# A change to a kernel

A Trainium2 kernel in raw Bass. Each change is traced through the code before it is run; then its result is given, and at the end why.

## The inputs

From the reference program:

~~~python
D_MODEL = 2048
BATCH = 1
SEQ = 256
DEPTH = 2
CHUNK = 64
Q_BLOCK = 128
N_MIXERS = 2
N_MLA_LAYERS = (DEPTH + 1) // 2
N_FOX_LAYERS = DEPTH // 2
MLA_HEADS = 16
MLA_Q_LORA = 512
MLA_KV_LORA = 512
MLA_NOPE_DIM = 128
MLA_ROPE_DIM = 64
MLA_V_DIM = 128
ROPE_THETA = 10000.0
FOX_HEADS = 16
FOX_HEAD_DIM = D_MODEL // FOX_HEADS
D_FF = -(-8 * D_MODEL // (3 * 256)) * 256
DEEPNORM_ALPHA = (2 * DEPTH) ** 0.25
DEEPNORM_BETA = (8 * DEPTH) ** -0.25
LN_EPS = 1e-5
RMS_EPS = 1e-6
kernel_name = "hybrid_mla_fox_deepnorm_adaln_trunk"
~~~

The reference program's inputs, by name, type and shape:

~~~text
x: float32 [1, 256, 2048]
c: float32 [1, 2048]
positions: int32 [1, 256]
ada_w: float32 [2, 2048, 12288]
ada_b: float32 [2, 12288]
ln1_g: float32 [2, 2048]
ln1_b: float32 [2, 2048]
ln2_g: float32 [2, 2048]
ln2_b: float32 [2, 2048]
ffn_w1: float32 [2, 2048, 5632]
ffn_w3: float32 [2, 2048, 5632]
ffn_w2: float32 [2, 5632, 2048]
mla_w_down: float32 [1, 2048, 1088]
mla_q_norm: float32 [1, 512]
mla_w_uq: float32 [1, 512, 3072]
mla_kv_norm: float32 [1, 512]
mla_w_uk: float32 [1, 512, 2048]
mla_w_uv: float32 [1, 512, 2048]
mla_w_o: float32 [1, 2048, 2048]
fox_w_in: float32 [1, 2048, 6160]
fox_b_f: float32 [1, 16]
fox_w_o: float32 [1, 2048, 2048]
~~~

## The kernel

This version passes the check below. Parts that the changes do not touch are left out, as marked.

~~~python
from contextlib import ExitStack
import numpy as np
import concourse.bass as bass
from concourse import mybir
F32 = mybir.dt.float32
F32R = mybir.dt.float32r
I32 = mybir.dt.int32
ALU = mybir.AluOpType
ACT = mybir.ActivationFunctionType
P = 128
D = 2048
S = 256
T = S // P
KC = D // P
# ... lines 15 to 18 left out
LORA = 512
LC = LORA // P
ROPE = 64
RH = ROPE // 2
QH = DH + ROPE
ROPE_THETA = 10000.0
D_FF = -(-8 * D // (3 * 256)) * 256
# ... lines 26 to 33 left out
NB = 512
UC = 2
UNIT = UC * NB
RING = 5
DMA_SCRATCH = 2048
MODS = 6
SH_A, SC_A, G_A, SH_F, SC_F, G_F = range(MODS)
FF_PASSES = [6, 5]
assert sum(FF_PASSES) * NB == D_FF
U_CHUNKS = max(FF_PASSES) * NB // P
GROUPS = 4
# ... lines 45 to 48 left out
MLA_GROUP = 2 * 2 + 2 + 2
FOX_GROUP = 3 * KC // UC
PROJ = (GROUPS * MLA_GROUP, GROUPS * FOX_GROUP)
GROUP_UNITS = (MLA_GROUP, FOX_GROUP)
TICKS = H + 3
PAIRS = KC // UC
# ... lines 55 to 57 left out
STASH = END - RING
OUT_PIECES = 4
ON_PE = 3
HOLD = 6
# ... lines 62 to 69 stand in the diff
             + [(0, q, c) for c in range(KC) for q in (SC_F, SH_F)]
             + [(l, q, c) for l, q in ((0, G_F), (1, SC_A), (1, SH_A),
                                       (1, G_A), (1, SC_F), (1, SH_F), (1, G_F)) for c in range(KC)])
LATE_C = KC - 2 * UC
# ... lines 74 to 78 left out
def ada_slots():
    slots = []
# ... lines 81 to 103 left out
        self.unit = self.pe = self.block = self.turn = self.turn_act = self.step = self.ada = 0
# ... lines 105 to 121 left out
U_BLOCKS = sum(FF_PASSES)
LAST_U = RING
FOX_BLOCK = 4 * GROUPS + 4 + 2 * U_BLOCKS - 1 + 4 * len(FF_PASSES)
def two_pi_parts():
    left, parts = 2 * np.pi, []
    for _ in range(4):
# ... lines 128 to 132 left out
def trunk(nc, A, rows, u_store, qk_store, out):
# ... lines 134 to 136 left out
    at = [base]
    def place_at(name, shape, dt, offset):
        return nc.alloc_sbuf_tensor_at(name, shape, dt, offset=offset)
    def new(name, shape, dt=F32):
# ... lines 141 to 143 left out
    KB = 1024
    a0 = at[0]
    hT_hi = new("hT_hi", [P, KC, S], F32R)
    hT_lo = new("hT_lo", [P, KC, S], F32R)
# ... lines 148 to 178 left out
    sums = place_at("sums", [P, T, NB], F32, b0 + 44 * KB)
# ... lines 180 to 192 left out
    silu_all = place_at("silu", [P, T, NB], F32, c0)
    u = place_at("u", [P, T, NB], F32, c0 + 4 * KB)
    u_squares = place_at("u_squares", [P, T, NB], F32, c0 + 8 * KB)
    u_rows = place_at("u_rows", [P, T, QUADS, P], F32, c0 + 12 * KB)
    xa = new("xa", [P, T, D])
# ... lines 198 to 203 stand in the diff
    d0 = at[0]
    tmp = new("tmp", [P, 2, NB])
    rope_t = place_at("rope_t", [P, 4, T * HG * RH], F32, d0)
    ident = new("ident", [P, P])
# ... lines 208 to 220 left out
    spare = new("spare", [P, 1])
# ... lines 222 to 270 left out
    def u_chunks(tile, n, i):
        first = 4 * (i - n * FF_PASSES[0])
# ... lines 273 to 277 left out
    with ExitStack() as ctx:
        ps = ctx.enter_context(nc.psum_tensor("ps", [P, 8, NB], F32))
        def sem(name):
            return ctx.enter_context(nc.semaphore(name))
        c_in = sem("c_in")
        cols_in = sem("cols_in")
        small_in = sem("small_in")
        x_in = sem("x_in")
        down_in = [sem(f"down_in{i}") for i in range(DOWN_SLOTS)]
        ada_in = [sem(f"ada_in{i}") for i in range(11)]
# ... lines 288 to 294 stand in the diff
        c_active = sem("c_active")
        ones_ready = sem("ones_ready")
        c_spread = sem("c_spread")
        c_ready = sem("c_ready")
        lat_ready = sem("lat_ready")
        bias_ready = sem("bias_ready")
        ada_done = sem("ada_done")
# ... lines 302 to 306 left out
        hi_ready = sem("hi_ready")
        lo_ready = sem("lo_ready")
        units_used = sem("units_used")
# ... lines 310 to 356 left out
        u_flipped = sem("u_flipped")
# ... lines 358 to 365 left out
        out_ready = sem("out_ready")
        diag_ready = sem("diag_ready")
        centred = sem("centred")
# ... lines 369 to 374 stand in the diff
        narrow = PROJ[0] + 4 * PAIRS + 3 * D_FF // P * 4 // UC + PAIRS
        def f_weights(slot):
            return whi[:, slot, 0:2 * KC * H].rearrange("p (c a n) -> p c a n", c=KC, a=2)
        def flat(tile):
            return tile[:, :, :].rearrange("p c s -> p (c s)")
        def split_hi(n):
# ... lines 381 to 386 stand in the diff
            return QB if layer == 0 and k % MLA_GROUP < 4 else NB
        @block.sync
        def _(sp):
            pl = Place()
            sp.dma_start(c_bc[0:1, :], A["c"]).then_inc(c_in, 16)
            sp.dma_start(cols[:, :], A["cols"]).then_inc(cols_in, 16)
            sp.dma_start(xa[:, :, :], x_d).then_inc(x_in, 16)
            for c in range(KC):
                if c >= DOWN_SLOTS:
                    sp.wait_ge(down_used, c - DOWN_SLOTS + 1)
                if c == KC - 1:
                    sp.wait_ge(ada_in[ADA_SLOT[ADA_HEAD - 3]], 16 * ada_loads(ADA_HEAD - 3))
# ... lines 399 to 408 stand in the diff
                for j, name in enumerate(names):
                    sp.dma_start(ln_bc[:, j, :], A[name][layer].partition_broadcast(P)
                                 ).then_inc(ln_in, 16)
            def qk_out(g, which):
                b = FOX_BLOCK + 3 * g + which
                sp.wait_ge(pair_read[b % 2], pair_uses(b + 1, b % 2))
                if g > 0 and which == 0:
                    sp.wait_ge(q_moved, 16 * QUADS * T * g)
                if g > 0 and which == 1:
                    sp.wait_ge(k_moved[(g - 1) % 2], 16 * QUADS * T * ((g - 1) // 2 + 1))
# ... lines 419 to 421 left out
            def q_back(g):
                sp.wait_ge(qk_stored, 16 * (2 * g + 1))
                if g > 0:
                    sp.wait_ge(q_by_head, g)
# ... lines 426 to 430 left out
            def k_back(g):
                sp.wait_ge(qk_stored, 16 * (2 * g + 2))
                if g >= 2:
                    sp.wait_ge(scored, H + (g - 1) * HG)
# ... lines 435 to 451 left out
            def u_out(l, i):
                b = l * U_BLOCKS + i
                sp.wait_ge(u_flipped, b + 1)
                sp.wait_ge(u_low_ready, b)
                sp.dma_start(u_store[b % 2].rearrange("q x t a s -> (q x) (t a s)"),
                             squares_of(l, i)[:, :, :].rearrange("p t n -> p (t n)")
                             ).then_inc(u_stored, 16)
            def u_back(l, i):
                b = l * U_BLOCKS + i
                sp.wait_ge(u_stored, 16 * (b + 1))
                for a in range(QUADS):
                    for t in range(T):
# ... lines 464 to 473 stand in the diff
                                for j in range(SPLIT):
                                    load(A[name][l, at + j])
                            for j in range(SPLIT, PAIRS):
                                for name, at in beside:
                                    load(A[name][l, at + j])
# ... lines 479 to 500 left out
            sp.wait_ge(ada_in[ADA_SLOT[ADA_HEAD - 2]], 16 * ada_loads(ADA_HEAD - 2))
# ... lines 502 to 526 left out
            for t in range(T):
                for n in range(OUT_PIECES - (ON_PE if t == T - 1 else 0)):
                    sp.wait_ge(out_ready, t * OUT_PIECES + n + 1)
                    sp.dma_start(out_d[:, t, n * NB:(n + 1) * NB], xa[:, t, n * NB:(n + 1) * NB]
                                 ).then_inc(out_done, 16)
            sp.wait_ge(out_done, 16 * T * OUT_PIECES)
        @block.gpsimd
        def _(pool):
            def load_ada(n):
                l, q, c = ADA_ORDER[n]
                if ada_slot_free(n):
                    pool.wait_ge(ada_done, ada_slot_free(n))
                if ADA_SLOT[n] >= 9:
                    pool.wait_ge(units_used, PROJ[0])
                elif ADA_SLOT[n] >= 7 and not ada_slot_free(n):
                    pool.wait_ge(down_used, KC)
                if n == ADA_HEAD - 1:
                    w = ada_buffer(n)
                    pool.dma_start(w[:, 0:D // 2], A["ada_w"][l, q, c, :, 0:D // 2]).then_inc(ada_first_half, 16)
                    pool.dma_start(w[:, D // 2:D], A["ada_w"][l, q, c, :, D // 2:D]).then_inc(ada_other_half, 16)
                else:
                    pool.dma_start(ada_buffer(n), A["ada_w"][l, q, c]).then_inc(ada_in[ADA_SLOT[n]], 16)
# ... lines 549 to 562 left out
            for o in (0, 2 * P):
                nc.gpsimd.memset(mla_mask[0:CHUNK, o + CHUNK:o + P], MASKED).then_inc(consts, 1)
                nc.gpsimd.affine_select(out=fox_mask[:, o:o + P], in_=fox_mask[:, o:o + P],
                                        compare_op=ALU.is_ge, fill=MASKED, base=0,
# ... lines 567 to 572 stand in the diff
            def widths():
                for layer in range(LAYERS):
                    for k in range(PROJ[layer]):
                        yield UC * unit_width(layer, k)
                        if layer == 1 and k == PAIRS - 1:
# ... lines 578 to 599 stand in the diff
                    split()
            def units(n):
                for _ in range(n):
                    pl.pe += 1
                    ahead()
# ... lines 605 to 607 left out
            def evict(dst, scale=1.0):
                act.wait_ge(units_used, pl.pe)
# ... lines 610 to 642 left out
            def u_high(l, n, i):
                b = l * U_BLOCKS + i
                act.wait_ge(u_moved[b % 2], 16 * QUADS * T * (b // 2 + 1))
                nc.scalar.activation(u_chunks(uT_hi, n, i), by_chunk(l, i), ACT.Copy).then_inc(u_high_ready, 1)
# ... lines 647 to 701 left out
            def norm_out():
# ... lines 703 to 711 left out
                nc.scalar.activation(diag, ident[:, :], ACT.Copy, scale=rstd[:, 1:2]).then_inc(diag_ready, 1)
# ... lines 713 to 719 left out
            def proj_done(layer, k):
# ... lines 721 to 733 left out
                if layer == 1 and r % PAIRS == PAIRS - 1:
                    if r // PAIRS < 2:
                        pl.block += 1
                    if r // PAIRS == 1:
# ... lines 738 to 740 left out
                        nc.scalar.activation(fox_qT[:, g % 2, :, :].rearrange("p c (q s) -> p c q s", s=QUAD),
                                             q_rows[:, :, :, :].rearrange("p t q (c s) -> p c (t q) s", s=QUAD),
                                             ACT.Copy).then_inc(q_by_head, 1)
# ... lines 744 to 748 left out
            def gate_out(layer, q):
                act.wait_ge(gate_squared, pl.gate)
                by_quad = rows[pl.gate].rearrange("(c a s) -> a c s", c=KC, s=QUAD)
                for a in range(QUADS):
                    act.dma_start(by_quad[a], gate_squares[a * QUAD + KC:(a + 1) * QUAD, :]).then_inc(gate_row, 16)
                pl.gate += 1
# ... lines 755 to 757 left out
            def attention(layer):
                rotary = layer == 0
                done = [GROUP_UNITS[layer]]
# ... lines 761 to 778 left out
                def o_high(i):
# ... lines 780 to 785 left out
                    if layer == 0 and i == H // 2:
                        act.wait_ge(ada_done, ada_last(7))
                    nc.scalar.activation(o_chunk(layer, i)[0], src, ACT.Copy).then_inc(o_hi, 1)
                for i in range(TICKS):
# ... lines 790 to 838 left out
                    if i == H:
                        act.wait_ge(ada_done, ada_last(2))
                        gate_in()
                if rotary:
                    o_copy(H - 1)
                o_high(H - 1)
                gap(gaps[3])
# ... lines 846 to 856 stand in the diff
                            for t in range(T):
                                ins = nc.scalar.activation(silu[:, t, :], ps[:, 2 * THIRD + t, :], ACT.Silu)
                            ins.then_inc(third_silu, 1)
                            units(PAIRS)
                            act.wait_ge(ada_done, max(ada_last(9), ada_last(10)))
# ... lines 862 to 868 left out
                        act.wait_ge(units_used, pl.pe)
                        pair = pl.block % 2
                        act.wait_ge(pair_read[1 - pair], pair_uses(pl.block, 1 - pair))
                        for t in range(T):
                            ins = nc.scalar.activation(silu[:, t, :], ps[:, 2 * pair + t, :], ACT.Silu)
# ... lines 874 to 880 stand in the diff
                    units(LAST_U)
                    u_high(l, n, first + nb - 1)
                    if n == 0:
                        gate_in()
                    units(4 * 4 * nb // UC - LAST_U - ends(l) * (n == len(FF_PASSES) - 1))
                    pl.block += 4
                    first += nb
            act.dma_start(pos_i[:, :], A["pos"]).then_inc(small_in, 16)
            act.dma_start(inv[:, :], A["inv_freq"].partition_broadcast(P)).then_inc(small_in, 16)
            act.dma_start(bf[:, :], A["fox_b_f"][0].partition_broadcast(P)).then_inc(small_in, 16)
            act.wait_ge(eps_ready, 2)
            act.wait_ge(c_in, 16)
            nc.scalar.activation(c_bc[0:1, :], c_bc[0:1, :], ACT.Silu).then_inc(c_active, 1)
            act.wait_ge(c_spread, D // NB)
# ... lines 895 to 902 left out
            for c in range(KC):
# ... lines 904 to 906 left out
                act.wait_ge(ada_done, 2 * c + 2)
# ... lines 908 to 910 left out
            def lat_copy(which):
                act.wait_ge(lat_ready, which + 1)
                nc.scalar.activation(lat[:, which, 0, :], ps[:, 2 * which, :], ACT.Copy).then_inc(lat_act, 1)
            def lat_squares(which):
                act.wait_ge(lat_dve, which + 1)
# ... lines 916 to 957 left out
            act.wait_ge(units_used, narrow + 1)
            nc.scalar.activation(f_row[:, :], ps[0:2 * H, 6, 0:S], ACT.Copy).then_inc(f_done, 1)
# ... lines 960 to 972 left out
            ffn(1)
            norm_out()
            assert pl.unit == len(width)
# ... lines 976 to 982 stand in the diff
            def own():
                dve.wait_ge(dve_step, pl.step)
            def chain(ins):
                mark(ins)
                own()
            def split():
                s = pl.unit % RING
                n = KC * H if pl.unit == narrow else UNIT
                if pl.unit < PROJ[0]:
                    n = UC * unit_width(0, pl.unit)
# ... lines 993 to 1004 stand in the diff
            def ahead():
                while pl.unit < min(pl.pe + RING, total):
                    split()
            def units(n):
                for _ in range(n):
                    pl.pe += 1
                    ahead()
            def ada(n=1):
                for _ in range(n):
# ... lines 1014 to 1018 left out
                    if pl.ada == ADA_HEAD - 1:
# ... lines 1020 to 1025 left out
                        nc.vector.tensor_tensor_reduce(w[:, D // 2:D], w[:, D // 2:D], c_bc[:, D // 2:D], 1.0,
                                                       mod[:, q, c:c + 1], ALU.mult, ALU.add,
                                                       mod[:, q, c:c + 1]).then_inc(ada_done, 1)
                        pl.ada += 1
                        continue
                    dve.wait_ge(ada_in[ADA_SLOT[pl.ada]], 16 * ada_loads(pl.ada))
                    nc.vector.tensor_tensor_reduce(w, w, c_bc[:, :], 1.0, adab_col[:, q, c:c + 1],
                                                   ALU.mult, ALU.add, mod[:, q, c:c + 1]
                                                   ).then_inc(ada_done, 1)
                    pl.ada += 1
                    if c == KC - 1 and (l, q - l * MODS) in ((0, G_F), (1, G_A), (1, G_F)):
                        dve.wait_ge(ada_done, pl.ada)
                        k = 2 * l + (q - l * MODS == G_F)
                        if k > 1:
                            dve.wait_ge(gate_row, 16 * (1 + QUADS * (k - 1)))
# ... lines 1041 to 1050 stand in the diff
                o = slice(first * S, (first + UC) * S)
                src = tmp[:, pl.turn % 2, :]
                chain(nc.vector.tensor_copy(flat(hT_hi)[:, o], src))
                nc.vector.tensor_tensor(flat(hT_lo)[:, o], src, flat(hT_hi)[:, o].bitcast(F32),
                                        ALU.subtract).then_inc(turned_out, 1)
                pl.turn += 1
                pl.turn_act += 1
            def half_affine(t, first, half):
# ... lines 1059 to 1064 left out
                hi, lo = (x[:, c:c + UC, t * P:(t + 1) * P] for x in (hT_hi, hT_lo))
# ... lines 1066 to 1075 left out
            def flip(l, i, made):
                b = l * U_BLOCKS + i
                if b >= 1:
                    dve.wait_ge(u_moved[(b - 1) % 2], 16 * QUADS * T * ((b - 1) // 2 + 1))
                dve.wait_ge(pair_read[1 - pl.block % 2], pair_uses(pl.block, 1 - pl.block % 2))
                nc.vector.transpose(squares_of(l, i)[:, :, :], made[:, :, :]).then_inc(u_flipped, 1)
            def u_low(l, n, i):
                dve.wait_ge(u_high_ready, l * U_BLOCKS + i + 1)
                nc.vector.tensor_tensor(u_chunks(uT_lo, n, i), by_chunk(l, i),
                                        u_chunks(uT_hi, n, i).bitcast(F32), ALU.subtract
                                        ).then_inc(u_low_ready, 1)
# ... lines 1087 to 1110 left out
            def residual(col, last, raw=False):
                dve.wait_ge(units_used, pl.pe)
                dve.wait_ge(gate_copied, 16 * pl.gate)
                pair = pl.block % 2
# ... lines 1115 to 1118 left out
                ins.then_inc(pair_read[pair], 1)
                pl.block += 1
                dve.wait_ge(pair_read[pair], pair_uses(pl.block, pair))
# ... lines 1122 to 1129 left out
            def affine_cols(part, layer, to_layer, sh, sc, a=0, b=KC):
                q = to_layer * MODS
                if (to_layer, sc) == (0, SC_F):
                    dve.wait_ge(ada_done, ADA_HEAD + KC + 2 * b)
                else:
                    dve.wait_ge(ada_done, max(ada_end(to_layer, sh), ada_end(to_layer, sc)))
# ... lines 1136 to 1141 left out
            def weigh(t, col):
                pair = pl.block % 2
# ... lines 1144 to 1189 left out
            def norm_turn(k, columns):
# ... lines 1191 to 1218 left out
                if k == 0:
                    def sums(pattern):
# ... lines 1221 to 1303 left out
            def rope_keys():
                x0, x1 = (ps[:, 6:8, n * RH:(n + 1) * RH] for n in range(2))
                parts = [rope_t[:, n, 0:T * RH].rearrange("p (t f) -> p t f", t=T) for n in range(4)]
# ... lines 1307 to 1312 left out
            def rope_queries(g):
# ... lines 1314 to 1317 left out
                parts = [rope_t[:, n, :].rearrange("p (t b f) -> p t b f", t=T, b=2) for n in range(4)]
                t0, t1, t2, t3 = rope(x0, x1, cs, sn, *parts)
                mark(nc.vector.tensor_tensor(x0, t0, t1, ALU.subtract))
                nc.vector.tensor_tensor(x1, t2, t3, ALU.add).then_inc(q_roped, 1)
                dve.wait_ge(q_roped, g + 2)
                own()
            def flip_qk(g, which):
                dve.wait_ge(units_used, pl.pe)
                if 2 * g + which > 0:
                    dve.wait_ge(qk_stored, 16 * (2 * g + which))
                pair = pl.block % 2
                nc.vector.transpose(qk_squares[:, 0, :], ps[:, 2 * pair, :])
                nc.vector.transpose(qk_squares[:, 1, :], ps[:, 2 * pair + 1, :]
                                    ).then_inc(pair_read[pair], 1)
                pl.block += 1
            def proj_done(layer, k):
                g, r = divmod(k, GROUP_UNITS[layer])
                if layer == 0:
                    pl.block += r % 2
                    if r == 5:
                        pair = pl.block % 2
                        dve.wait_ge(pair_read[1 - pair], pair_uses(pl.block - 1, 1 - pair))
                        dve.wait_ge(pair_read[pair], pair_uses(pl.block - 1, pair))
# ... lines 1341 to 1345 left out
            def attention(layer, scale, mask):
                done = [GROUP_UNITS[layer]]
# ... lines 1348 to 1353 left out
                def o_low(i):
                    dve.wait_ge(o_hi, H * layer + i + 1)
                    if layer == 0 and i == H // 2:
                        dve.wait_ge(ada_done, ada_last(8))
                    hi, lo = o_chunk(layer, i)
# ... lines 1359 to 1391 left out
            def w_o(layer):
# ... lines 1393 to 1397 left out
                for k in range(PAIRS):
                    units(1)
                    if layer == 0 and k % 2 == 1:
# ... lines 1401 to 1406 stand in the diff
                first = 0
# ... lines 1408 to 1413 stand in the diff
                                units(2)
                                scale_g(t, 0)
                            units_with_ada(PAIRS - SPLIT, 2)
                            u_low(l, n, 0)
                            dve.wait_ge(units_used, pl.pe)
# ... lines 1419 to 1425 left out
                            continue
                        if (l, n, i) == (0, 0, 2):
                            own()
                            for t in range(T):
                                units(2)
# ... lines 1431 to 1444 stand in the diff
                        for t in range(T):
                            ins = nc.vector.tensor_tensor(u_of(l, n, i)[:, t, :], silu_of(l, n, i)[:, t, :],
                                                          ps[:, 2 * pair + t, :], ALU.mult)
                        ins.then_inc(pair_read[pair], 1)
# ... lines 1449 to 1465 left out
            nc.vector.tensor_scalar(biases, biases, 1.0, None, ALU.add).then_inc(bias_ready, 1)
# ... lines 1467 to 1489 left out
            nc.vector.tensor_scalar(ang[:, 5, :, :], ang[:, 3, :, :], -1.0, float(np.pi / 2),
                                    ALU.mult, ALU.add).then_inc(angles, 1)
            ada(ADA_HEAD - 4)
            def lat_copy(which):
                dve.wait_ge(lat_ready, which + 1)
                nc.vector.tensor_copy(lat[:, which, 1, :], ps[:, 2 * which + 1, :]).then_inc(lat_dve, 1)
# ... lines 1496 to 1539 left out
            nc.vector.tensor_tensor(f[2], f_both[:, :, 1, :], f[3], ALU.add).then_inc(turned_out, 1)
# ... lines 1541 to 1591 left out
        def _(pe):
# ... lines 1593 to 1622 left out
            def part(n, pair, t, parts, low, first, end, chunks=range(UC)):
                for c in chunks:
                    hi, lo = parts[c]
# ... lines 1626 to 1638 left out
            def split_end(units, norm):
                pair = pl.block % 2
# ... lines 1641 to 1659 left out
            def pair_free(block):
                if block >= 2:
                    pe.wait_ge(pair_read[block % 2], pair_uses(block, block % 2))
# ... lines 1663 to 1670 left out
            def norm_turn(k):
# ... lines 1672 to 1676 left out
                first = pl.turn - 1
                pair = pl.block % 2
                chunks = [[(hT_hi[:, UC * m + c, :], hT_lo[:, UC * m + c, :]) for c in range(UC)]
# ... lines 1680 to 1751 left out
            def attention(layer, q_tile, qpe_tile, k_tile, v_tile):
                rotary = qpe_tile is not None
                done = [GROUP_UNITS[layer]]
# ... lines 1755 to 1761 left out
                def evicted(h, n):
                    for pair in range(2):
                        pe.wait_ge(pair_read[pair], pair_uses(first_block + h // HG * blocks + n, pair))
                blocks = 4 if rotary else 3
                first_block = pl.block - blocks
                for i in range(TICKS):
# ... lines 1768 to 1781 left out
                    if rotary and i == GATE_TICK:
                        pe.wait_ge(ada_done, ada_end(0, G_A))
# ... lines 1784 to 1847 left out
            def w_o(layer):
# ... lines 1849 to 1851 left out
                parts = [[o_chunk(layer, UC * j + c) for c in range(UC)] for j in range(PAIRS)]
                for b in range(2):
                    pair_free(pl.block)
                    for j in range(PAIRS - SPLIT * b):
                        unit(pl.block % 2, NB, parts[j], j == 0, j == PAIRS - 1)
# ... lines 1857 to 1866 stand in the diff
                            for j in range(PAIRS):
                                product(j, KC, hT_hi, hT_lo)
                            continue
                        else:
                            for j in range(PAIRS):
                                product(j, KC, hT_hi, hT_lo)
                        if (l, n, i) != (0, 0, 0):
# ... lines 1874 to 1879 stand in the diff
                        for j in range(count - end):
                            if b == 0 and j == 0:
                                pe.wait_ge(u_low_ready, made - 1)
                            if b == 0 and j == (4 * nb - 4) // UC:
                                pe.wait_ge(u_low_ready, made)
# ... lines 1885 to 1903 left out
            def turn_latent(which):
                pe.wait_ge(lat_act, which + 1)
                pe.wait_ge(lat_dve, which + 1)
# ... lines 1907 to 1957 left out
            pe.wait_ge(lo_ready, pl.unit + 1)
# ... lines 1959 to 1963 left out
            ins.then_inc(units_used, 1)
# ... lines 1965 to 2008 left out
    units = w.reshape(l, k // (UC * P), UC, P, n // width, width).transpose(0, 4, 1, 3, 2, 5)
# ... lines 2010 to 2012 left out
def kernel(**inputs):
# ... lines 2014 to 2028 left out
    key = given["mla_w_down"][:, :, 2 * LORA:].reshape(1, D, RH, 2).transpose(0, 1, 3, 2)
# ... lines 2030 to 2044 left out
    A = {name: nc.dram_tensor(f"in_{name}", a.shape, mybir.dt.from_np(a.dtype),
                              kind="ExternalInput").ap() for name, a in arrays.items()}
# ... lines 2047 to 2053 left out
~~~

## The check

Each version is built for the chip and then run in the instruction-level simulator with its race detector on. The run must end, and the outputs must be finite and agree with the reference within bounds. A version can fail by a data race, a semaphore race, a deadlock, NaN or inf, wrong values, a read of memory that it has not written, or a refusal by the build. The simulator fills memory that was never written with NaN and refuses most reads of bytes that still belong to an earlier tile.

## Change 1, to the kernel above

~~~diff
--- before.py
+++ after.py
@@ -62,8 +62,65 @@
 FOX_F = PAIRS + 1
 FOX_CUM = 2 * PAIRS + 3
 TWIN = 32
-TOTAL = sum(PROJ) + 1 + 2 * (4 * PAIRS + 3 * D_FF // P * 4 // UC)
+NAIVE = sum(PROJ) + 1 + 2 * (4 * PAIRS + 3 * D_FF // P * 4 // UC)
+FAST_FROM = 4
+MIXES = 2
+FAST_GROUPS = range(MIXES)
+PLAIN_UNITS = range(2 * MIXES, PAIRS)
+FAST_BLOCKS = range(FAST_FROM, sum(FF_PASSES))
+S1, S2, S3, S4 = range(4)
+W1, W3 = "ffn_w1", "ffn_w3"
+def fast_units():
+    half = len(PLAIN_UNITS) // 2
+    w1 = [("plain", j, W1, j, None) for j in PLAIN_UNITS]
+    w3 = [("plain", j, W3, j, None) for j in PLAIN_UNITS]
+    def mixes(kind, name, which, onto=None):
+        return [(kind, g, name, 2 * g + which, onto) for g in FAST_GROUPS]
+    return (mixes("B11", W1, 0) + mixes("B21", W1, 1) + mixes("B22", W3, 1) + w1[:half]
+            + mixes("T1", W3, 0, "B11") + mixes("T3", W3, 0, "B22") + w1[half:]
+            + mixes("T2", W3, 1, "T1") + w3[:half]
+            + mixes("T4", W1, 1, "T2") + w3[half:])
+FAST_UNITS = fast_units()
+FAST_COUNT = len(FAST_UNITS)
+AT = {kind: 1 + max(n for n, u in enumerate(FAST_UNITS) if u[0] == kind) for kind in ("B11", "T1", "T2", "T3", "T4")}
+MORE_RAW = 2
+MIX_AT = 5
+RAWS = RING + MORE_RAW
+TOTAL = NAIVE + len(FAST_BLOCKS) * (FAST_COUNT - 2 * PAIRS)
 LAST_DOWN = TOTAL - 4 * FF_PASSES[-1] * 4 // UC
+FFN_1 = NAIVE - 3 * D_FF // P * 4 // UC
+def unit_kinds():
+    kinds, first = [None] * FFN_1, 0
+    for nb in FF_PASSES:
+        for i in range(first, first + nb):
+            kinds += FAST_UNITS if i in FAST_BLOCKS else [None] * (2 * PAIRS)
+        kinds += [None] * (4 * 4 * nb // UC)
+        first += nb
+    return kinds
+UNIT_KINDS = unit_kinds()
+assert len(UNIT_KINDS) == TOTAL
+FAST_START = next(n for n, kind in enumerate(UNIT_KINDS) if kind)
+def raw_slots():
+    slots, before, loads = [], [], []
+    last = [-1] * RAWS
+    used = [0] * RAWS
+    held = {}
+    for n, kind in enumerate(UNIT_KINDS):
+        if n < FAST_START:
+            s = n % RING
+        elif kind and kind[4]:
+            s = held.pop((kind[4], kind[1]))
+        else:
+            s = min((m for m in range(RAWS) if m not in held.values()), key=lambda m: last[m])
+        if kind and any(u[4] == kind[0] for u in FAST_UNITS):
+            held[kind[0], kind[1]] = s
+        slots.append(s)
+        before.append(last[s] + 1)
+        last[s] = n
+        used[s] += 1
+        loads.append(used[s])
+    return slots, before, loads
+RAW_SLOT, RAW_FREE, RAW_LOADS = raw_slots()
 ADA_HEAD = 2 * KC
 ADA_ORDER = ([(0, q, c) for c in range(KC) for q in (SC_A, SH_A)]
              + [(0, G_A, c) for c in range(KC)]
@@ -198,6 +255,13 @@
     gate = new("gate", [P, D])
     c_bc = new("c_bc", [P, D])
     ada_w = new("ada_w", [P, 2, D])
+    c_at, w_at = at[0] - 24 * KB, at[0] - 16 * KB
+    assert 4 * D == 8 * KB
+    mix32 = place_at("mix32", [P, 2 * UC * MIXES, S], F32, c_at)
+    raw_more = place_at("raw_more", [P, MORE_RAW, UNIT], F32, c_at)
+    s_hi = place_at("s_hi", [P, 4, UC * MIXES, P], F32R, w_at)
+    s_32 = place_at("s_32", [P, 4, UC * MIXES, P], F32, w_at + 8 * KB)
+    s_lo = place_at("s_lo", [P, 4, UC * MIXES, P], F32R, w_at + 8 * KB)
     raw = new("raw", [P, RING, UNIT])
     whi = new("whi", [P, RING, UNIT], F32R)
     wlo = new("wlo", [P, RING, UNIT], F32R)
@@ -288,7 +352,7 @@
         ada_first_half = sem("ada_first_half")
         ada_other_half = sem("ada_other_half")
         ada_half_done = sem("ada_half_done")
-        raw_in = [sem(f"raw_in{i}") for i in range(RING)]
+        raw_in = [sem(f"raw_in{i}") for i in range(RAWS)]
         ln_in = sem("ln_in")
         out_done = sem("out_done")
         consts = sem("consts")
@@ -369,6 +433,15 @@
         last_rstd = sem("last_rstd")
         piece_summed = sem("piece_summed")
         piece_out = sem("piece_out")
+        mix_summed = sem("mix_summed")
+        mix_high = sem("mix_high")
+        mix_ready = sem("mix_ready")
+        first_copied = sem("first_copied")
+        fifth_copied = sem("fifth_copied")
+        sixth_read = sem("sixth_read")
+        left_done = sem("left_done")
+        fast_silu = sem("fast_silu")
+        right_read = sem("right_read")
         block = ctx.enter_context(nc.Block())
         n_small = 3
         n_consts = 5 + 2 + 4
@@ -381,6 +454,9 @@
             return end_hi[:, n - (TOTAL - STASH), :] if n >= TOTAL - STASH else whi[:, n % RING, :]
         def split_lo(n):
             return end_lo[:, n - (TOTAL - STASH), :] if n >= TOTAL - STASH else wlo[:, n % RING, :]
+        def raw_of(n):
+            s = RAW_SLOT[n]
+            return raw[:, s, :] if s < RING else raw_more[:, s - RING, :]
         def ends(layer):
             return END if layer == LAYERS - 1 else SPLIT
         def unit_width(layer, k):
@@ -399,10 +475,12 @@
                 sp.dma_start(down_w[:, c % DOWN_SLOTS, :], A["mla_w_down"][0, c * P:(c + 1) * P, :]
                              ).then_inc(down_in[c % DOWN_SLOTS], 16)
             def load(source):
-                s = pl.unit % RING
-                if pl.unit >= RING:
-                    sp.wait_ge(lo_ready, pl.unit - RING + 1)
-                sp.dma_start(raw[:, s, 0:source.shape[-1]], source).then_inc(raw_in[s], 16)
+                n = pl.unit
+                if RAW_FREE[n]:
+                    sp.wait_ge(lo_ready, RAW_FREE[n])
+                if RAW_SLOT[n] >= RING:
+                    sp.wait_ge(mix_ready, 1)
+                sp.dma_start(raw_of(n)[:, 0:source.shape[-1]], source).then_inc(raw_in[RAW_SLOT[n]], 16)
                 pl.unit += 1
             def load_ln(k, names, layer, wait, value):
                 sp.wait_ge(wait, value)
@@ -464,10 +542,26 @@
                         sp.dma_start(rows_of(l, i)[a * QUAD:(a + 1) * QUAD, t, :, :],
                                      u_store[b % 2][:, :, t, a, :].rearrange("q x s -> x q s")
                                      ).then_inc(u_moved[b % 2], 16)
+            def load_fast(i):
+                plain = 0
+                for kind, g, name, j, onto in FAST_UNITS:
+                    if onto:
+                        pl.unit += 1
+                        continue
+                    load(A[name][1, i * PAIRS + j])
+                    plain += kind == "plain"
+                    if i not in [sum(FF_PASSES[:n]) for n in range(len(FF_PASSES))]:
+                        if kind == "plain" and plain == 2:
+                            u_out(1, i - 1)
+                        if kind == "plain" and plain == 3:
+                            u_back(1, i - 1)
             def load_ffn(l):
                 first = 0
                 for nb in FF_PASSES:
                     for i in range(first, first + nb):
+                        if l == 1 and i in FAST_BLOCKS:
+                            load_fast(i)
+                            continue
                         if (l, i) == (0, 0):
                             beside = [("ffn_w1", 0), ("ffn_w3", 0), ("ffn_w1", PAIRS)]
                             for name, at in beside:
@@ -567,6 +661,20 @@
                                         pattern=[[-1, P]], channel_multiplier=1).then_inc(consts, 1)
             for n in range(7, len(ADA_ORDER)):
                 load_ada(n)
+            n, first = FFN_1, 0
+            for nb in FF_PASSES:
+                for i in range(first, first + nb):
+                    if i not in FAST_BLOCKS:
+                        n += 2 * PAIRS
+                        continue
+                    for kind, g, name, j, onto in FAST_UNITS:
+                        if onto:
+                            pool.wait_ge(lo_ready, RAW_FREE[n])
+                            pool.dma_start(raw_of(n), A[name][1, i * PAIRS + j], accum_op=ALU.add
+                                           ).then_inc(raw_in[RAW_SLOT[n]], 16)
+                        n += 1
+                n += 4 * 4 * nb // UC
+                first += nb
         @block.scalar
         def _(act):
             pl = Place()
@@ -578,22 +686,22 @@
                             yield KC * H
                     for _ in range(4 * PAIRS):
                         yield UNIT
-                    for _ in range(3 * D_FF // P * 4 // UC):
+                    for _ in range(3 * D_FF // P * 4 // UC + layer * (TOTAL - NAIVE)):
                         yield UNIT
             width = list(widths())
             def split():
                 s, n = pl.unit % RING, width[pl.unit]
-                act.wait_ge(raw_in[s], 16 * (pl.unit // RING + 1))
+                act.wait_ge(raw_in[RAW_SLOT[pl.unit]], 16 * RAW_LOADS[pl.unit])
                 if pl.unit >= TOTAL - STASH:
                     act.wait_ge(units_used, LAST_DOWN)
                 elif pl.unit >= RING:
                     act.wait_ge(units_used, pl.unit - RING + 1)
                 if pl.unit == narrow:
-                    nc.scalar.activation(f_weights(s)[:, :, 0, :], raw[:, s, 0:n].rearrange("p (c n) -> p c n", c=KC),
+                    nc.scalar.activation(f_weights(s)[:, :, 0, :], raw_of(pl.unit)[:, 0:n].rearrange("p (c n) -> p c n", c=KC),
                                          ACT.Copy).then_inc(hi_ready, 1)
                     pl.unit += 1
                     return
-                nc.scalar.activation(split_hi(pl.unit)[:, 0:n], raw[:, s, 0:n], ACT.Copy).then_inc(hi_ready, 1)
+                nc.scalar.activation(split_hi(pl.unit)[:, 0:n], raw_of(pl.unit)[:, 0:n], ACT.Copy).then_inc(hi_ready, 1)
                 pl.unit += 1
             def ahead():
                 while pl.unit < min(pl.pe + RING, len(width)):
@@ -846,11 +954,32 @@
             def w_o():
                 units(2 + 2 * PAIRS - SPLIT)
                 pl.block += 4
+            def fast_block(n, i):
+                b = i - FAST_FROM
+                units(AT["B11"] + 4)
+                act.wait_ge(units_used, pl.pe - 4)
+                act.wait_ge(u_flipped, U_BLOCKS + i)
+                nc.scalar.activation(silu_all[:, 0, :], ps[:, 0, :], ACT.Copy).then_inc(first_copied, 1)
+                units(AT["T1"] - AT["B11"] - 4)
+                act.wait_ge(units_used, pl.pe)
+                nc.scalar.activation(u[:, 1, :], ps[:, 1, :], ACT.Copy).then_inc(fifth_copied, 1)
+                units(AT["T3"] - AT["T1"])
+                if i > sum(FF_PASSES[:n]):
+                    u_high(1, n, i - 1)
+                units(AT["T4"] + 1 - AT["T3"])
+                act.wait_ge(left_done, b + 1)
+                nc.scalar.activation(silu_all[:, :, :], silu_all[:, :, :], ACT.Silu).then_inc(fast_silu, 1)
+                units(FAST_COUNT - AT["T4"] - 1)
             def ffn(l):
                 units(PAIRS - SPLIT if l > 0 else 3)
                 first = 0
                 for n, nb in enumerate(FF_PASSES):
                     for i in range(nb):
+                        if l == 1 and first + i in FAST_BLOCKS:
+                            fast_block(n, first + i)
+                            if (n, i) == (0, nb - 1):
+                                gate_out(l, G_F)
+                            continue
                         silu = silu_of(l, n, i)
                         if (l, n, i) == (0, 0, 1):
                             act.wait_ge(units_used, pl.pe)
@@ -874,7 +1003,13 @@
                         free_pair(ins)
                         if i > 0:
                             u_high(l, n, first + i - 1)
-                        units(2 if (l, n, i) == (0, 0, 0) else PAIRS)
+                        if l == 1 and first + i == FAST_FROM - 1:
+                            units(MIX_AT)
+                            act.wait_ge(mix_summed, 1)
+                            nc.scalar.activation(s_hi[:, :, :, :], s_32[:, :, :, :], ACT.Copy).then_inc(mix_high, 1)
+                            units(PAIRS - MIX_AT)
+                        else:
+                            units(2 if (l, n, i) == (0, 0, 0) else PAIRS)
                         if (n, i) == (0, nb - 1):
                             gate_out(l, G_F)
                         pl.block += 1
@@ -976,7 +1111,7 @@
         @block.vector
         def _(dve):
             pl = Place()
-            total = sum(PROJ) + 1 + 2 * (4 * PAIRS + 3 * D_FF // P * 4 // UC)
+            total = TOTAL
             def mark(ins):
                 ins.then_inc(dve_step, 1)
                 pl.step += 1
@@ -993,12 +1128,12 @@
                 dve.wait_ge(hi_ready, pl.unit + 1)
                 if pl.unit == narrow:
                     nc.vector.tensor_tensor(f_weights(s)[:, :, 1, :],
-                                            raw[:, s, 0:n].rearrange("p (c n) -> p c n", c=KC),
+                                            raw_of(pl.unit)[:, 0:n].rearrange("p (c n) -> p c n", c=KC),
                                             f_weights(s)[:, :, 0, :].bitcast(F32),
                                             ALU.subtract).then_inc(lo_ready, 1)
                     pl.unit += 1
                     return
-                nc.vector.tensor_tensor(split_lo(pl.unit)[:, 0:n], raw[:, s, 0:n],
+                nc.vector.tensor_tensor(split_lo(pl.unit)[:, 0:n], raw_of(pl.unit)[:, 0:n],
                                         split_hi(pl.unit)[:, 0:n].bitcast(F32),
                                         ALU.subtract).then_inc(lo_ready, 1)
                 pl.unit += 1
@@ -1041,10 +1176,10 @@
                         nc.vector.transpose(gate_squares[:, :],
                                             mod[:, q - 1:q + 1, :].rearrange("p m c -> p (m c)")
                                             ).then_inc(gate_squared, 1)
-            def units_with_ada(n, spare=0):
+            def units_with_ada(n, spare=0, every=3):
                 for k in range(n):
                     units(1)
-                    if pl.pe % 3 == 0 and k < n - spare:
+                    if pl.pe % every == 0 and k < n - spare:
                         ada()
             def turn_affine(first):
                 dve.wait_ge(turned_act, pl.turn_act + 1)
@@ -1401,6 +1536,52 @@
                         ada()
                 residual(2, True, layer == 0)
                 units(PAIRS - SPLIT - (1 if layer == 0 else 0))
+            def mix_inputs():
+                assert pl.ada == len(ADA_ORDER), pl.ada
+                dve.wait_ge(ada_done, pl.ada)
+                chunks = 2 * UC * MIXES
+                chain(nc.vector.tensor_tensor(mix32[:, :, :], hT_hi[:, 0:chunks, :].bitcast(F32),
+                                              hT_lo[:, 0:chunks, :].bitcast(F32), ALU.add))
+                of = mix32[:, :, :].rearrange("p (g x c) (t n) -> p x t g c n", x=2, c=UC, t=T)
+                out = s_32[:, :, :, :].rearrange("p s (g c) n -> p s g c n", c=UC)
+                (a11, a21), (a12, a22) = ([of[:, x, t] for t in range(T)] for x in range(2))
+                s = [out[:, n] for n in range(4)]
+                mark(nc.vector.tensor_tensor(s[S1], a21, a22, ALU.subtract))
+                mark(nc.vector.tensor_tensor(s[S3], a11, a21, ALU.subtract))
+                own()
+                chain(nc.vector.tensor_tensor(s[S2], s[S1], a11, ALU.subtract))
+                nc.vector.tensor_tensor(s[S4], s[S2], a12, ALU.add).then_inc(mix_summed, 1)
+            def mix_low():
+                dve.wait_ge(mix_high, 1)
+                nc.vector.tensor_tensor(s_lo[:, :, :, :], s_32[:, :, :, :], s_hi[:, :, :, :].bitcast(F32),
+                                        ALU.subtract).then_inc(mix_ready, 1)
+            def fast_block(n, i):
+                b = i - FAST_FROM
+                units(AT["T3"])
+                if i > sum(FF_PASSES[:n]):
+                    u_low(1, n, i - 1)
+                units(AT["T2"] - AT["T3"])
+                dve.wait_ge(units_used, pl.pe)
+                dve.wait_ge(first_copied, b + 1)
+                chain(nc.vector.tensor_tensor(u[:, 0, :], silu_all[:, 0, :], ps[:, 2, :], ALU.add))
+                nc.vector.tensor_tensor(silu_all[:, 1, :], u[:, 0, :], ps[:, 3, :], ALU.add).then_inc(sixth_read, 1)
+                units(1)
+                dve.wait_ge(fifth_copied, b + 1)
+                dve.wait_ge(sixth_read, b + 1)
+                chain(nc.vector.tensor_tensor(u[:, 0, :], u[:, 1, :], u[:, 0, :], ALU.subtract))
+                mark(nc.vector.tensor_tensor(u[:, 1, :], u[:, 1, :], silu_all[:, 1, :], ALU.subtract))
+                units(AT["T4"] - AT["T2"] - 1)
+                dve.wait_ge(units_used, pl.pe)
+                own()
+                nc.vector.tensor_tensor(silu_all[:, :, :], silu_all[:, :, :], ps[:, 4:6, :], ALU.add
+                                        ).then_inc(left_done, 1)
+                units(FAST_COUNT - AT["T4"])
+                dve.wait_ge(units_used, pl.pe)
+                nc.vector.tensor_tensor(u[:, :, :], u[:, :, :], ps[:, 6:8, :], ALU.add).then_inc(right_read, 1)
+                dve.wait_ge(right_read, b + 1)
+                dve.wait_ge(fast_silu, b + 1)
+                chain(nc.vector.tensor_tensor(u[:, :, :], silu_all[:, :, :], u[:, :, :], ALU.mult))
+                flip(1, i, u)
             def ffn(l):
                 if l > 0:
                     units(PAIRS - SPLIT - T)
@@ -1408,6 +1589,9 @@
                 for n, nb in enumerate(FF_PASSES):
                     last = n == len(FF_PASSES) - 1
                     for i in range(nb):
+                        if l == 1 and first + i in FAST_BLOCKS:
+                            fast_block(n, first + i)
+                            continue
                         if (l, n, i) == (0, 0, 1):
                             units(1)
                             for t in range(T):
@@ -1431,14 +1615,20 @@
                                 scale_b(t)
                             units_with_ada(PAIRS - 2 * T)
                         elif (n, i) != (0, 0):
-                            units_with_ada(PAIRS)
+                            units_with_ada(PAIRS, 0, 2 if l == 1 and first + i == FAST_FROM - 1 else 3)
                         pl.block += 1
                         if i > 0:
                             u_low(l, n, first + i - 1)
                         if (l, n, i) == (0, 0, 0):
                             units(1)
+                        elif l == 1 and first + i == FAST_FROM - 1:
+                            units(1)
+                            mix_inputs()
+                            units(MIX_AT)
+                            mix_low()
+                            units(PAIRS - 1 - MIX_AT)
                         else:
-                            units_with_ada(PAIRS, 2)
+                            units_with_ada(PAIRS, 0 if (l, i) == (1, FAST_FROM - 2) else 2)
                         dve.wait_ge(units_used, pl.pe)
                         pair = pl.block % 2
                         dve.wait_ge(pair_read[1 - pair], pair_uses(pl.block, 1 - pair))
@@ -1857,10 +2047,88 @@
                     if b == 0:
                         pl.block += 1
                 split_end(parts[PAIRS - SPLIT:], 2 * layer)
+            def operand(bank, stationary, first, end):
+                s = pl.unit % RING
+                pe.wait_ge(hi_ready, pl.unit + 1)
+                for c, (hi, lo) in enumerate(stationary):
+                    for a in (hi, lo):
+                        nc.tensor.matmul(ps[:, bank, :], a, whi[:, s, c * NB:(c + 1) * NB],
+                                         start=(first and c == 0 and a is hi), stop=False)
+                pe.wait_ge(lo_ready, pl.unit + 1)
+                for c, (hi, lo) in enumerate(stationary):
+                    ins = nc.tensor.matmul(ps[:, bank, :], hi, wlo[:, s, c * NB:(c + 1) * NB],
+                                           start=False, stop=(end and c == UC - 1))
+                ins.then_inc(units_used, 1)
+                pl.unit += 1
+            def plain_unit(pair, j, first, end):
+                s = pl.unit % RING
+                parts = [(hT_hi[:, UC * j + c, :], hT_lo[:, UC * j + c, :]) for c in range(UC)]
+                pe.wait_ge(hi_ready, pl.unit + 1)
+                for c, (hi, lo) in enumerate(parts):
+                    for a in (hi, lo):
+                        for t in range(T):
+                            nc.tensor.matmul(ps[:, 2 * pair + t, :], a[:, t * P:(t + 1) * P],
+                                             whi[:, s, c * NB:(c + 1) * NB],
+                                             start=(first and t == 1 and c == 0 and a is hi), stop=False)
+                pe.wait_ge(lo_ready, pl.unit + 1)
+                for c, (hi, lo) in enumerate(parts):
+                    for t in range(T):
+                        ins = nc.tensor.matmul(ps[:, 2 * pair + t, :], hi[:, t * P:(t + 1) * P],
+                                               wlo[:, s, c * NB:(c + 1) * NB], start=False,
+                                               stop=(end[t] and c == UC - 1))
+                ins.then_inc(units_used, 1)
+                pl.unit += 1
+            def rows_of_h(g, x, t):
+                c = UC * (2 * g + x)
+                return [(hT_hi[:, c + k, t * P:(t + 1) * P], hT_lo[:, c + k, t * P:(t + 1) * P])
+                        for k in range(UC)]
+            def mixed(n, g):
+                return [(s_hi[:, n, UC * g + k, :], s_lo[:, n, UC * g + k, :]) for k in range(UC)]
+            def fast_block(i):
+                b = i - FAST_FROM
+                pair_free(pl.block)
+                pair_free(pl.block + 1)
+                if b == 0:
+                    pe.wait_ge(mix_ready, 1)
+                for kind, j, name, _, _ in FAST_UNITS:
+                    first, end = j == 0, j == MIXES - 1
+                    if kind == "B11":
+                        if b and first:
+                            pe.wait_ge(first_copied, b)
+                        operand(0, rows_of_h(j, 0, 0), first, end)
+                    if kind == "T1":
+                        if b and first:
+                            pe.wait_ge(fifth_copied, b)
+                        operand(1, mixed(S1, j), first, end)
+                    if kind == "T2":
+                        if b and first:
+                            pe.wait_ge(sixth_read, b)
+                        operand(2, mixed(S2, j), first, end)
+                    if kind == "T3":
+                        if b and first:
+                            pe.wait_ge(sixth_read, b)
+                        operand(3, mixed(S3, j), first, end)
+                    if kind == "B21":
+                        if b and first:
+                            pe.wait_ge(left_done, b)
+                        operand(4, rows_of_h(j, 1, 0), first, False)
+                    if kind == "T4":
+                        operand(5, rows_of_h(j, 1, 1), False, end)
+                    if kind == "B22":
+                        if b and first:
+                            pe.wait_ge(right_read, b)
+                        operand(6, mixed(S4, j), first, False)
+                    if kind == "plain":
+                        end = j == PLAIN_UNITS[-1]
+                        plain_unit(2 if name == W1 else 3, j, j == PLAIN_UNITS[0],
+                                   (end, end and name == W3))
             def ffn(l):
                 made = l * U_BLOCKS
                 for n, nb in enumerate(FF_PASSES):
                     for i in range(nb):
+                        if l == 1 and made - l * U_BLOCKS + i in FAST_BLOCKS:
+                            fast_block(made - l * U_BLOCKS + i)
+                            continue
                         if (n, i) == (0, 0):
                             norm_turn(2 * l)
                         elif (l, n, i) == (0, 0, 1):
@@ -1874,6 +2142,10 @@
                             for j in range(PAIRS):
                                 product(j, KC, hT_hi, hT_lo)
                     made += nb
+                    if l == 1:
+                        done = sum(i < made - U_BLOCKS for i in FAST_BLOCKS)
+                        for read in (first_copied, fifth_copied, sixth_read, left_done, right_read):
+                            pe.wait_ge(read, done)
                     for b in range(4):
                         count = 4 * nb // UC
                         end = ends(l) if n == len(FF_PASSES) - 1 and b == 3 else 0
~~~

### Trace

1. The diff, hunk by hunk.
 - Constants: NAIVE, FAST_FROM=4, MIXES=2, MORE_RAW=2, MIX_AT=5, RAWS=7, a unit list, and `raw_slots()` giving RAW_SLOT, RAW_FREE, RAW_LOADS.
 - Buffers: mix32 and raw_more share the bytes of c_bc. s_hi, s_32 and s_lo lie over ada_w, with s_lo on s_32.
 - Semaphores: raw_in grows to 7, and nine new ones appear.
 - sync: `load` uses RAW_SLOT and waits on lo_ready and mix_ready. `load_fast` is new.
 - gpsimd: accumulating DMAs onto held raw slots.
 - scalar: split reads raw_of, `fast_block` is new, and the mix_high copy sits inside block 3.
 - vector: total, split, an `every` argument, mix_inputs, mix_low, fast_block.
 - tensor: operand, plain_unit and fast_block over banks 0 to 7, with waits before the down projection.

2. The algebra. T1=B11+B12, T3=B12+B22, T2=T1+B22, T4=T2+B21. S1=a21-a22, S2=S1-a11, S3=a11-a21, S4=S2+a12.
 P1+P6+P7+P4 expands to a21B11+a22B21.
 P5-(P1+P6)+S4B22 expands to a11B12+a12B22.
 P5-(P1+P6+P7) expands to a21B12+a22B22.
 The vector lines form exactly these, so the values are right.

3. PSUM start flags. Bank 4 is started by B21 and bank 6 by B22, both ahead of the plain units. Banks 5 and 7 are started by plain units with t==1 and j==4, and T4 then adds onto bank 5 without a start. Each start clears one whole bank, and each bank holds one group. Matmul writes land in issue order, as the Trainium skill's PSUM page states. Nothing is lost here.

4. Bank reuse across fast blocks. Does a later block overwrite an unread bank? B11 waits first_copied, T1 fifth_copied, T2 and T3 sixth_read, B21 left_done, B22 right_read, each for value b. Plain units to banks 5 and 7 follow the B21 and B22 waits on the same queue. Closed by those lines.

5. Sizes. c_bc is 4·2048 = 8 KiB and ada_w 16 KiB, so c_at = at[0]-24 KiB is c_bc and w_at is ada_w. mix32 is 8·256·4 = 8 KiB; raw_more is 2·1024·4 = 8 KiB; s_hi is 4·4·128·4 = 8 KiB. All fit. s_lo written over s_32 is elementwise at identical addresses. `dve.wait_ge(ada_done, pl.ada)` orders the reuse after the last ada reads.

6. `assert pl.ada == len(ADA_ORDER)`. The order has 32+16+32+112 = 192 entries. Many ada() calls lie in left-out lines, so the total cannot be formed. The changes to `every` and `spare` appear aimed at it.

7. Unit numbers. PAIRS = 16//2 = 8. D_FF = 5632, so the ffn of one layer has 3·44·4//2 = 264 units, and FFN_1 = NAIVE-264. Blocks 0 to 3 take 64 units, so FAST_START = FFN_1+64, written F below. Block 3 is units F-16 to F-1, its second half F-8 to F-1.

8. Raw slots at F. For n < F, `s = n % RING` uses slots 0 to 4 only, so last[5] = last[6] = -1. At n = F no slot is held, and `min(..., key=lambda m: last[m])` gives slot 5, which is then held for B11. Unit F+1 takes slot 6. RAW_FREE is 0 for both, so lo_ready is not awaited. Both meet `if RAW_SLOT[n] >= RING: sp.wait_ge(mix_ready, 1)`. The first unit of block 4 therefore cannot load before mix_ready. That wait does protect mix32 from being overwritten by raw_more.

9. Who raises mix_ready? Only mix_low on the vector engine, after `dve.wait_ge(mix_high, 1)`. mix_high is raised only by the scalar engine, after `units(MIX_AT)` and a wait on mix_summed. Question: do the engines need unit F before they reach those lines?

10. Scalar engine. In block 3, `act.wait_ge(units_used, pl.pe)` guards the silu read of the first product, so pl.pe is at least F-8 there; fast_block's `pl.pe - 4` wait after AT["B11"]+4 also assumes alignment at F after eight more units.
 Then units(5) runs: pl.pe goes F-7, F-6, F-5, F-4, F-3, and `ahead` splits while pl.unit < pl.pe+5. At F-5 it stops after unit F-1. At F-4 the bound is F+1, so it must split unit F.
 That split begins `act.wait_ge(raw_in[RAW_SLOT[pl.unit]], 16 * RAW_LOADS[pl.unit])`, which is raw_in[5] ≥ 16. This comes before the mix_high activation on the same queue.

11. Is raw_in[5] raised otherwise? The pool's accumulating DMA on that slot waits lo_ready ≥ F+1 or more, which needs unit F's low split. No other DMA names slot 5. So raw_in[5] stays 0 until sync passes the mix_ready wait.

12. Vector engine, same question. At the end of block 3 `dve.wait_ge(units_used, pl.pe)` guards the product read, so pl.pe is at least F after 1+5+2 units, and F-2 at mix_low. Its `ahead` bound there is F+3, so it must split F, F+1 and F+2 before mix_low. Each waits hi_ready for a unit that the scalar engine never splits. A second closed loop.

13. Could the pl.pe counters lag and save it? The scalar chain needs pl.pe ≤ F-5 at the mix point, a lag of two or more. Then the silu and product waits would not cover their own products, which the checked version relies on. A lead only worsens it. So the cycle stands: sync waits mix_ready; mix_ready needs mix_high; mix_high sits behind the split of F; that split needs sync's load.

14. Correction to a possible escape: units F-1 and below use slots 0 to 4 and pass freely, so the tensor engine finishes block 3. This frees nothing, because units_used is not the missing value.

15. The remaining places, briefly. In fast blocks, the load of the eighth unit waits for the split of unit 2, which the vector engine does ahead of the previous flip, so u_out after it does not stall. The steady state looks sound. The stall precedes all of it.

16. Weighing. The cycle depends on no timing: every schedule reaches it at the end of layer 1's block 3, before any fast block is multiplied. No race was found on the way in the printed lines. The unseen ada count is the one thing that could stop the build sooner. The forecast is a deadlock among sync, scalar and vector over mix_ready and raw_in[5].

Verdict before the run: it deadlocks (chance of passing: 4 in 100).

### Result

The version deadlocked.

~~~text
DeadlockException: Deadlock detected!
simulate(): machine quiescent with 11 timeline(s) still parked — deadlock:
  Core 0: DVE waits for ACT, ACT waits for PL, PL waits for DVE.
  Core 0: DVE is stuck at I-8305 (TensorTensor, kernel.py:1136): hi_ready (Sem143) is 521 and must be >= 522. ACT I-5021 (Activation, kernel.py:704) would add 1, but comes 1 instruction after I-5020, where ACT is stuck; 241 more instructions would add to it.
  Core 0: ACT is stuck at I-5020 (EventSemaphore, just before kernel.py:704): raw_in5 (Sem126) is 0 and must be >= 16. PL I-2435 (DMACopy, kernel.py:673) would add 16, but PL is stuck at it; 33 more instructions would add to it.
  Core 0: PL is stuck at I-2435 (DMACopy, kernel.py:673): lo_ready (Sem144) is 521 and must be >= 522. DVE I-8305 (TensorTensor, kernel.py:1136) would add 1, but DVE is stuck at it; 241 more instructions would add to it.
  Core 0: SP is stuck at I-1497 (DMACopy, kernel.py:483): mix_ready (Sem213) is 0 and must be >= 1. DVE I-8311 (TensorTensor, kernel.py:1556) would add 1, but co
~~~

## Trying a fix

Steps 8, 10 and 12 found this fault. `FAST_START` is 457+64 = 521: `raw_in5` at 0 stops ACT there, DVE's `hi_ready` is 521 of 522, and SP waits `mix_ready`; SP's line is cut. The repair must mix before unit 521 is split, so `MIX_AT` is at most 2.

~~~diff
--- before.py
+++ after.py
@@ -85,5 +85,5 @@
 AT = {kind: 1 + max(n for n, u in enumerate(FAST_UNITS) if u[0] == kind) for kind in ("B11", "T1", "T2", "T3", "T4")}
 MORE_RAW = 2
-MIX_AT = 5
+MIX_AT = 2
 RAWS = RING + MORE_RAW
 TOTAL = NAIVE + len(FAST_BLOCKS) * (FAST_COUNT - 2 * PAIRS)
~~~

With 2, the scalar engine copies at pl.pe = 515 and the vector engine runs `mix_low` at 516, so their `ahead` bounds are 520 and 521 and neither splits unit 521 first. The scalar engine has still split every unit that the vector engine needs before `mix_inputs`, whose bound is 519. The alignment of the scalar count rests on left-out lines. The fast blocks have not run yet, so a hidden race or wrong value there is the main risk. Chance of passing: 80 in 100.

The patched version stopped with an error in the simulator.

~~~text
RuntimeError: Attempt to update semaphore #126 raw_in5 in software dma but it must start at 0 and instead its value is 16
~~~

### A second try, on top of the first

The first fault is gone: `raw_in5` reached 16, which needs `mix_ready`. Another one that it hid now shows. The message names `raw_in5` at 16 on an update by a software DMA that must find it at 0. Unit 521, the first B11, loads slot 5 from sync and adds 16. Its T1 partner then issues the pool's `accum_op` DMA on the same slot, whose `then_inc(raw_in[RAW_SLOT[n]], 16)` goes to that used semaphore. Change 1's pool hunk mixed the two kinds of DMA, and every held slot has the same slip. The Trainium skill's DMA page asks for a dedicated semaphore, 0 at first DMA use. The repair supplies `raw_added`, one per slot, counts loads and accumulations apart in `raw_slots`, and lets the scalar split wait for the kind its unit has.

~~~diff
--- before.py
+++ after.py
@@ -105,4 +105,5 @@
     last = [-1] * RAWS
     used = [0] * RAWS
+    added = [0] * RAWS
     held = {}
     for n, kind in enumerate(UNIT_KINDS):
@@ -118,6 +119,7 @@
         before.append(last[s] + 1)
         last[s] = n
-        used[s] += 1
-        loads.append(used[s])
+        counts = added if kind and kind[4] else used
+        counts[s] += 1
+        loads.append(counts[s])
     return slots, before, loads
 RAW_SLOT, RAW_FREE, RAW_LOADS = raw_slots()
@@ -354,4 +356,5 @@
         ada_half_done = sem("ada_half_done")
         raw_in = [sem(f"raw_in{i}") for i in range(RAWS)]
+        raw_added = [sem(f"raw_added{i}") for i in range(RAWS)]
         ln_in = sem("ln_in")
         out_done = sem("out_done")
@@ -672,5 +675,5 @@
                             pool.wait_ge(lo_ready, RAW_FREE[n])
                             pool.dma_start(raw_of(n), A[name][1, i * PAIRS + j], accum_op=ALU.add
-                                           ).then_inc(raw_in[RAW_SLOT[n]], 16)
+                                           ).then_inc(raw_added[RAW_SLOT[n]], 16)
                         n += 1
                 n += 4 * 4 * nb // UC
@@ -692,5 +695,7 @@
             def split():
                 s, n = pl.unit % RING, width[pl.unit]
-                act.wait_ge(raw_in[RAW_SLOT[pl.unit]], 16 * RAW_LOADS[pl.unit])
+                kind = UNIT_KINDS[pl.unit]
+                landed = raw_added if kind and kind[4] else raw_in
+                act.wait_ge(landed[RAW_SLOT[pl.unit]], 16 * RAW_LOADS[pl.unit])
                 if pl.unit >= TOTAL - STASH:
                     act.wait_ge(units_used, LAST_DOWN)
~~~

Each semaphore now has one kind of DMA, and `raw_added` starts at 0. An accumulation still follows its load through `lo_ready`, which follows the scalar engine's wait on `raw_in`; the next load of the slot follows the accumulated unit's `lo_ready`. So no two DMAs on a slot overlap. Seven semaphores are added; the first message numbers `mix_ready` 213, so 256 should hold them. The fast blocks run for the first time, and a race or wrong value in left-out lines could still show. Chance of passing: 77 in 100.

The patched version passed the check.

The run confirms that both edits together cure both faults; the `raw_added` split was not run alone, nor the patched version on a chip. No wait is added, but `MIX_AT` shortens by three units the prefetched work between `mix_summed` and `mix_low`. The first try's "must mix before unit 521 is split" is too strong: keeping the first fast units on the five old slots would also open the cycle. The scalar count was a guess at left-out lines.

## Why change 1 failed

An engine's queue is in order, so a split that `ahead` demands before the producing line must not need that line's semaphore. Before the change `load` waited only for `lo_ready` of a unit one ring back, so that wait could not be for work behind the load's own split.

The second fault has its own rule, which the message gives: a semaphore must be 0 when a software DMA first raises it. Before the change only sync raised `raw_in`.

A chip would hang too in the deadlock: the waits can never be satisfied, a cause of hangs that the Trainium skill's page on debugging hangs lists.

The trace in hindsight. The forecast of a deadlock was right. Step 10 decided it, with steps 8 and 12. The message draws its ring through PL, whose accumulation would also raise `raw_in5`; the load that unit 521 needs is SP's, which waits for `mix_ready`.

Step 11 is false in "No other DMA names slot 5": T1, T2 and T4 accumulate there in turn, and SP loads it again later. All of them come after unit 521's load, so the cycle stands.

The trace missed the second fault. Step 11 has the pool's accumulating DMA raise the same `raw_in[5]` as sync's load and asks only when it comes, and step 15 calls the steady state sound.

The start of pl.pe in block 3 rested on left-out lines; step 13 bounded it. Step 6 is settled too: the simulator ran, so the ada assert held. Apart from S1 to S4, the algebra and bank waits of steps 2 and 4 were not reached in this version; the patched version keeps those lines and passes.

To carry over. When a new load waits for a value that compute engines produce, count how far each engine's prefetch loop runs before the producing line, and check that it does not demand that very load. When a second kind of DMA joins a buffer, check also which semaphore it raises.
